# A change to a kernel

A Trainium2 kernel in raw Bass for eight cores. Each change is traced through the code before it is run; then its result is given, and at the end why.

## The inputs

From the reference program:

~~~python
D_MODEL = 1024
BATCH = 4
SEQ = 4096
DEPTH = 1
CONV_DIM = D_MODEL
CONV_GROUPS = 8
CONV_K = 3
MLSTM_HEADS = 4
MLSTM_DQK = 128
MLSTM_DV = 256
MLSTM_DIM = MLSTM_HEADS * MLSTM_DV
CHUNK = 128
D_FF = 2816
N_MOD = 6
EPS = 1e-6
IN_SIZES = (CONV_DIM, CONV_DIM, CONV_DIM,
            MLSTM_HEADS * MLSTM_DQK, MLSTM_HEADS * MLSTM_DQK,
            MLSTM_DIM, MLSTM_DIM, MLSTM_HEADS, MLSTM_HEADS,
            D_MODEL, D_MODEL)
N_IN = 3 * CONV_DIM + 2 * MLSTM_HEADS * MLSTM_DQK + 2 * MLSTM_DIM + 2 * MLSTM_HEADS + 2 * D_MODEL
F_GATE_OFFSET = 3 * CONV_DIM + 2 * MLSTM_HEADS * MLSTM_DQK + 2 * MLSTM_DIM + MLSTM_HEADS
kernel_name = "hybrid_conv_mlstm_adaln_block"
def setup_inputs(seed: int = 0) -> dict:
    key = jax.random.key(seed)
    ks = jax.random.split(key, 20)
    f32 = jnp.float32
    nrm = lambda k, shape, scale: jax.random.normal(k, shape, f32) * scale
    b_in = nrm(ks[6], (DEPTH, N_IN), 0.01)
    f_bias = jnp.linspace(3.0, 6.0, MLSTM_HEADS, dtype=f32)
    b_in = b_in.at[:, F_GATE_OFFSET:F_GATE_OFFSET + MLSTM_HEADS].add(f_bias)
    return {
        "x": nrm(ks[0], (BATCH, SEQ, D_MODEL), 1.0),
        "c": nrm(ks[1], (BATCH, D_MODEL), 1.0),
        "w_ada": nrm(ks[2], (DEPTH, D_MODEL, N_MOD * D_MODEL), 0.5 * D_MODEL ** -0.5),
        "b_ada": nrm(ks[3], (DEPTH, N_MOD * D_MODEL), 0.01),
        "g_norm_mix": 1.0 + nrm(ks[4], (DEPTH, D_MODEL), 0.05),
        "w_in": nrm(ks[5], (DEPTH, D_MODEL, N_IN), D_MODEL ** -0.5),
        "b_in": b_in,
        "conv_mix_w": nrm(ks[7], (DEPTH, CONV_K, CONV_DIM), CONV_K ** -0.5),
        "mlstm_head_g": 1.0 + nrm(ks[8], (DEPTH, MLSTM_HEADS, MLSTM_DV), 0.05),
        "w_proj_conv": nrm(ks[9], (DEPTH, CONV_DIM, D_MODEL), CONV_DIM ** -0.5),
        "w_proj_mlstm": nrm(ks[10], (DEPTH, MLSTM_DIM, D_MODEL), MLSTM_DIM ** -0.5),
        "w_out": nrm(ks[11], (DEPTH, D_MODEL, D_MODEL), D_MODEL ** -0.5),
        "g_norm_ffn": 1.0 + nrm(ks[12], (DEPTH, D_MODEL), 0.05),
        "w_up": nrm(ks[13], (DEPTH, D_MODEL, 2 * D_FF), D_MODEL ** -0.5),
        "conv_ffn_w": nrm(ks[14], (DEPTH, CONV_K, D_FF), CONV_K ** -0.5),
        "w_down": nrm(ks[15], (DEPTH, D_FF, D_MODEL), D_FF ** -0.5),
        "g_final": 1.0 + nrm(ks[16], (D_MODEL,), 0.05),
    }
~~~

## The kernel

This version passes the check below. Parts that the changes do not touch are left out, as marked.

~~~python
import numpy as np
import concourse.bass as bass
import concourse.mybir as mybir
from concourse.bass_utils import run_bass_kernel_spmd
from contextlib import ExitStack
F32 = mybir.dt.float32
BF16 = mybir.dt.bfloat16
AF = mybir.ActivationFunctionType
ALU = mybir.AluOpType
AX = mybir.AxisListType
D = 1024
DFF = 2816
# ... lines 13 to 17 left out
NPF = 16
# ... lines 19 to 29 left out
          [(C0 + i * 128, 128, 3072 + i * 128) for i in range(8)]]
TBS = [[(C0 - HAL, 512), (C0 - HAL + 512, 258), (C0 - HAL + 770, 258)], [(C0, 512), (C0 + 512, 512)]]
GROUPS = {"f": [[[0, 1, 2], [3, 4, 5], [6, 7, 8]], [[0, 1, 2, 3], [4, 5, 6, 7]]],
          "h2": [[[0, 1], [2, 3], [4, 5], [6, 7], [8]], [[0, 1], [2, 3], [4, 5], [6, 7]]]}
NCH = [9, 8]
T0S = [C0 - HAL, C0]
NT = C0 + 1024
XSEQ = [(c * 128, PLAST if c == NPF - 1 else 128) for c in range(NPF)] + [(2048 - HAL, HAL)] + [(2048 + i * 128, 128) for i in range(8)]
PGROUPS = [[0, 1], [2, 3, 4, 5], [6, 7, 8, 9], [10, 11, 12, 13], [14, 15]]
PGROUP_OF = {c: g for g, cs in enumerate(PGROUPS) for c in cs}
XF = [6, 7, 8, 0, 1, 2, 3, 4, 5]
def group_of(kind, st, c):
    return next(g for g, cs in enumerate(GROUPS[kind][st]) if c in cs)
def chunks_in(st, t0, n):
    return [c for c, (a, p, _) in enumerate(CHUNKS[st]) if a < t0 + n and t0 < a + p]
def groups_in(kind, st, t0, n):
    return sorted({group_of(kind, st, c) for c in chunks_in(st, t0, n)})
# ... lines 47 to 53 left out
def mix_orders(st):
    nb, nch = len(TBS[st]), NCH[st]
    fill, at, t = [], {}, 0.0
# ... lines 57 to 63 left out
    for c in range(nch):
        unit("v", c)
        if c == 0:
            fill.append((t, ("G5", st)))
# ... lines 68 to 73 left out
    for j in range(8):
        if st == 0 and j in ADA_AT:
            fill.append((t, ("ada", ADA_AT[j])))
# ... lines 77 to 86 left out
    for c in range(nch):
        m = max(first + c * period, at["v", c, 1] + 3.0)
        late = max(m + 15.0, gates_done + 3.0 + 2.0 * c)
        mem += [(m, ("S", c)), (m + 1.0, ("K", c)), (m + 4.0, ("X", c, 0)), (m + 4.01, ("X", c, 1)), (m + 7.0, ("P", c, 0)), (m + 8.0, ("P", c, 1)),
                (late, ("D", c, 0)), (late + 1.0, ("D", c, 1))]
    pe = [x for _, x in sorted(fill + mem, key=lambda e: e[0])]
    us = {"S": 0.3, "K": 0.3, "X": 0.45, "P": 0.25, "D": 0.25, "v": 1.71, "G5": 0.1, "ada": 2.0}
# ... lines 94 to 97 left out
    act = [(when[x], ("ev",) + x) for x in pe if x[0] in ("o", "x", "gc", "X", "G5")]
    dve = [(when[x], ("ev",) + x) for x in pe if x[0] in ("v", "S", "K", "P", "D", "c", "b", "G5", "ada")]
# ... lines 100 to 109 left out
    order = lambda v: [x for _, x in sorted(v, key=lambda e: e[0])]
    return pe, order(act), order(dve)
MIX = [mix_orders(0), mix_orders(1)]
FSEQ_PE = [("G1", 2), ("G2", 2), ("G3", 2), ("G5", 2), ("M", 0), ("M", 1), ("k", 0, 0), ("k", 1, 0), ("gs", 0), ("k", 2, 0), ("k", 3, 0),
           ("k", 0, 1), ("k", 1, 1), ("k", 2, 1), ("k", 3, 1)]
# ... lines 115 to 121 stand in the diff
        [("G0", 1), ("q", 0), ("G1", 1), ("q", 1), ("G2", 1), ("q", 2), ("G3", 1), ("q", 3), ("G4", 1), ("k", 0), ("k", 1), ("k", 2), ("k", 3)]]
NGC = {0: 9, 1: 8, 2: NPF}
PASSES = [[(0, None), (1, 0), (2, 1), (3, 2), (4, 3)], [(5, 4), (6, 5), (7, 6), (0, 7)]]
OUT_PE = [[("out", 0), ("out", 1), ("out", 2), ("out", 3), ("tr", 0), ("out", 4), ("out", 5), ("tr", 1), ("out", 6), ("out", 7), ("tr", 2), ("out", 8)],
          [("out", 0), ("out", 1), ("out", 2), ("out", 3), ("tr", 0), ("out", 4), ("out", 5), ("tr", 1), ("out", 6), ("out", 7), ("tr", 2)]]
OUT_ACT = [[("sq", 0), ("sq", 1), ("sq", 2), ("sq", 3), ("tr", 0), ("sq", 4), ("sq", 5), ("tr", 1), ("sq", 6), ("sq", 7), ("tr", 2), ("sq", 8)],
           [("sq", 0), ("sq", 1), ("sq", 2), ("sq", 3), ("tr", 0), ("sq", 4), ("sq", 5), ("tr", 1), ("sq", 6), ("sq", 7), ("tr", 2)]]
OUT_DVE = [[("out", 0), ("xn", 0), ("out", 1), ("out", 2), ("xn", 1), ("out", 3), ("xn", 2), ("tr", 0), ("out", 4), ("xn", 3), ("out", 5), ("xn", 4),
            ("tr", 1), ("out", 6), ("xn", 5), ("out", 7), ("xn", 6), ("tr", 2), ("out", 8), ("xn", 7), ("xn", 8)],
           [("out", 0), ("out", 1), ("xn", 0), ("out", 2), ("xn", 1), ("out", 3), ("xn", 2), ("tr", 0), ("out", 4), ("xn", 3), ("out", 5), ("xn", 4),
            ("tr", 1), ("out", 6), ("xn", 5), ("out", 7), ("xn", 6), ("tr", 2), ("xn", 7)]]
# ... lines 133 to 137 left out
def weight_tiles():
    out = {}
    for n in (2, 3):
        out["ada", n] = ("w_ada", n * TW, 8, 512)
    out["k", 0] = ("w_in", IN_K, 8, 512)
    for n in (0, 1):
        out["ada", n] = ("w_ada", n * TW, 8, 512)
    for st in range(2):
# ... lines 146 to 152 left out
        for h in range(2):
            for nm, o in (("x", IN_X), ("c", IN_C), ("b", IN_B)):
                out[nm, st, h] = ("w_in", o + h * TW, 8, 512)
            if st == 0:
                for n in (4 + 2 * h, 5 + 2 * h):
                    out["ada", n] = ("w_ada", n * TW, 8, 512)
# ... lines 159 to 188 left out
    def up(self, fam, *key, n=1):
        self.total[fam] = self.total.get(fam, 0) + n
        self.value[(fam,) + key] = self.total[fam]
        return self.sem(fam), n
    def at(self, fam, *key):
        return self.sem(fam), (1 if self.known is None else self.known[(fam,) + key])
# ... lines 195 to 200 left out
class Banks:
    def __init__(self, known):
        self.known, self.at, self.held, self.n, self.kept = known, {}, {}, 0, set()
    def _own(self, b, name, freed):
        before = self.held.get(b)
# ... lines 206 to 212 left out
        self.at[name] = b
# ... lines 214 to 219 left out
        self.at[name] = b
# ... lines 221 to 223 left out
        self.at[name] = b
        return b, self._own(b, name, freed)
    def of(self, name):
        return 0 if self.known is None else self.known[name]
class Slots:
# ... lines 229 to 235 left out
    def free(self, key, *behind):
        self.order.append((key, behind))
# ... lines 238 to 243 left out
def build(known):
    nc = bass.Bass("TRN2", target_bir_lowering=False)
    K = Ctx()
    K.nc = nc
    dram = lambda name, shape, kind="ExternalInput": nc.dram_tensor(name, list(shape), F32, kind=kind).ap()
    K.dr = {n: dram(n, s) for n, s in (
        ("xin", [4096, D]), ("pcol", [128, NPC]), ("bada_row", [1, 2048]), ("b_row", [1, 1536]), ("g_final", [1, D]),
        ("w_gate", [128, 64]), ("w_ada", [128, 12 * TW]), ("w_in", [128, 16 * TW]), ("w_proj_conv", [128, 2 * TW]),
        ("w_proj_mlstm", [128, 2 * TW]), ("w_out", [128, 2 * TW]), ("w_up_a", [128, 8 * DFF]), ("w_up_g", [128, 8 * DFF]),
        ("w_down", [128, 2 * 22 * 512]))}
    K.dr["y"] = dram("y", [2048, D], kind="ExternalOutput")
    with ExitStack() as es:
        K.T = Tally(nc, es, known and known["sem"])
        K.P = Banks(known and known["bank"])
        K.S = Slots(known and known["slot"])
# ... lines 259 to 264 left out
    return nc, {"sem": K.T.value, "bank": K.P.at, "slot": K.S.order}
# ... lines 266 to 269 left out
    K.identb = sb("identb", [128, 128], BF16)
    K.identf = sb("identf", [128, 128])
    K.maskf = sb("maskf", [128, 128])
    K.onesf = sb("onesf", [128, 128])
    K.onesb = sb("onesb", [128, 128], BF16)
    K.pcol = sb("pcol_t", [128, NPC])
    K.modc = sb("modc", [128, 48])
    K.G1 = sb("G1", [128, 8])
    K.G2 = sb("G2", [128, 8])
    K.bqs = sb("bqs", [128, 4])
    K.scol = sb("scol", [128, 8], BF16)
    K.scolbc = sb("scolbc", [128, 8, 128], BF16)
    K.wgate = sb("wgate", [128, 8, 8], BF16)
    K.gt1bc = sb("gt1bc", [128, D], BF16)
    K.gt2bc = sb("gt2bc", [128, D], BF16)
    K.gfinbc = sb("gfinbc", [128, D])
    K.bvbc = sb("bvbc", [128, D], BF16)
    K.C32 = sb("C32", [128, 4, 257])
    K.Cb = sb("Cb", [128, 4, 257], BF16)
    K.mcarry = sb("mcarry", [1, 4])
    K.uhalo = sb("uhalo", [128, 8, 2])
    K.ahalo = sb("ahalo", [128, NFF, 2])
    K.wslot = [sb(f"wslot{i}", [128, 8, 512], BF16) for i in range(NSLOT)]
    K.xt = [sb(f"xt{i}", [128, D])[:] for i in range(2)]
    K.xnb = [sb(f"xnb{i}", [128, D], BF16) for i in range(4)]
    K.sqj = sb("sqj", [128, D], BF16)
    K.stat = sb("stat", [128, 3 * 72])
    K.sml = [sb(f"sml{i}", [128, 12]) for i in range(2)]
    K.gmt = {n: sb("gm_" + n, [128, 64]) for n in ("abs", "e", "logf", "alpha", "b", "tmp", "wG", "sold", "dmin", "wGp", "wGpr")}
    K.gmr = {n: sb("gr_" + n, [1, 72]) for n in ("arow", "grow", "mb", "mp", "sold")}
    K.acol = sb("gm_acol", [128, 1])
    K.graw = sb("graw", [128, 16, 8])
    K.graws = sb("graws", [128, 9, 8])
    K.grow8 = sb("grow8", [128, 8])
    K.psum = es.enter_context(nc.psum_tensor("psum", [128, 8, 512], F32))
    sizes = {"A": 16640, "B": 16640, "C": 16640, "D": 27744, "E": 16640, "F": 22528}
    flat = sb("arena", [128, sum(sizes.values()) // 4])[:]
# ... lines 307 to 310 left out
    def at(region, o, shape, dt=F32):
        n = 1
        for s_ in shape[1:]:
            n *= s_
        b0 = off[region] + o
        if dt == BF16:
            v = flat[0:shape[0], b0 // 4:b0 // 4 + n // 2].bitcast(BF16)
        else:
            v = flat[0:shape[0], b0 // 4:b0 // 4 + n]
        if len(shape) == 3:
            v = v.rearrange("p (a b) -> p a b", b=shape[2])
        elif len(shape) == 4:
            v = v.rearrange("p (a b c) -> p a b c", b=shape[2], c=shape[3])
        return v
    K.hT = at("A", 0, [128, 8, NTP], BF16)
    K.sgoT = at("B", 0, [128, 8, NTP], BF16)
    K.qT = at("C", 0, [128, 4, NTP], BF16)
    K.kT = at("C", 8320, [128, 4, NTP], BF16)
    K.zT = at("C", 0, [128, 8, NTP], BF16)
    K.ktok = at("D", 0, [128, 9, 512], BF16)
    K.vaug = at("D", 9216, [128, 9, 4, 257], BF16)
    K.ycT = at("E", 0, [128, 8, NTP], BF16)
    K.x1 = at("D", 0, [128, 8, D])
    K.xt = K.xt + [at("C", i * 4096, [128, D]) for i in range(4)] + [at("A", i * 4096, [128, D]) for i in range(3)]
    K.xs = at("F", 0, [128, NTP])
    K.u = at("F", 4160, [128, NTP + 2])
    K.t3 = at("F", 8336, [128, NTP])
    K.sgf = [at("F", 0, [128, NTP]), at("F", 8336, [128, NTP])]
    K.Sm = [at("F", 12512 + i * 1024, [128, 4, 128], BF16) for i in range(2)]
    K.Xs = at("F", 14560, [128, 4, 257])
    K.sg = [at("F", i * 2080, [128, NTP], BF16) for i in range(2)]
    K.zc = [at("F", 4160 + i * 4160, [128, NTP]) for i in range(2)]
    K.badabc = at("F", 18688, [128, 512])
    K.act = ([at("B", j * 2080, [128, NTP], BF16) for j in range(8)] + [at("C", j * 2080, [128, NTP], BF16) for j in range(8)]
             + [at("F", j * 2080, [128, NTP], BF16) for j in range(6)])
    K.as_ = [at("F", 12480 + i * 4168, [128, NTP + 2]) for i in range(2)]
    K.t3f = [at("E", 16640 - 8320 + i * 4160, [128, NTP]) for i in range(2)]
    K.xnp = [at("D", i * 2048, [128, D], BF16) for i in range(13)] + [at("E", i * 2048, [128, D], BF16) for i in range(3)]
    K.kwp = at("B", 0, [128, 16, 512], BF16)
    K.hTp = [at("F", i * 8192, [128, 8, 512], BF16) for i in range(2)]
    K.MT = at("F", 0, [128, 8, 512], BF16)
    K.nsb = at("F", 16384, [128, 512])
    K.shn = [at("F", 18432 + i * 2048, [128, 512]) for i in range(2)]
    K.bkbc = at("E", 3 * 2048, [128, 512], BF16)
    K.shbc = at("E", 3 * 2048 + 1024, [128, 8, 128], BF16)
    K.rmsb = at("F", 16384, [128, NPF, 128], BF16)
    K.xnb = [t[:] for t in K.xnb] + [at("F", 8192 + i * 2048, [128, D], BF16) for i in range(4)] + [at("E", 9216, [128, D], BF16)]
# ... lines 358 to 361 left out
    K.wv = wv
    K.row = lambda n, c, w=1: K.gmr[n][0:1, c * 4:(c + w) * 4]
    names = ([("p", c) for c in range(NPF)] + [("f", st, i) for st in range(2) for i in range(NCH[st])]
             + [("h2", st, c) for st in range(2) for c in range(NCH[st])] + [("y", st, c) for st in range(2) for c in range(8)])
    K.stat_of = {n: i * 3 for i, n in enumerate(names)}
# ... lines 367 to 369 left out
    K.xnb_of, K.xnb_before, held = {}, {}, {}
    for name, i in seq:
        K.xnb_of[name] = i
        K.xnb_before[name] = held.get(i)
        held[i] = name
    K.xt_of, K.xt_before, held = {}, {}, {0: ("f", 0, 3), 1: ("f", 0, 4)}
    for n, name in enumerate([("r", 0, 0)] + [("f", 1, c) for c in range(8)]):
        K.xt_of[name] = n % 2
        K.xt_before[name] = held.get(n % 2)
# ... lines 379 to 384 left out
    kind, st, c = name
# ... lines 386 to 390 left out
def pe_program(K):
    pe, T, P, S, psum = K.nc.tensor, K.T, K.P, K.S, K.psum
# ... lines 393 to 402 left out
    def ada_cols(n):
        w = weights(("ada", n))
        b, olds = P.take(("ada", n), "dve_out")
        freed(olds)
        for cb in range(4):
            for k in range(8):
                ins = pe.matmul(psum[:, b, cb:cb + 1], lhsT=w[:, k, cb * 128:(cb + 1) * 128], rhs=K.scol[:, k:k + 1], start=(k == 0), stop=(k == 7))
        ins.then_inc(*T.up("psum", "ada", n))
    def ada_bcast(n):
# ... lines 412 to 416 left out
        ins.then_inc(*T.up("psum", "ada", n))
    def ada(n):
# ... lines 419 to 446 left out
    def unit_h(kind, name, st, key, col0, freed_by, blocks=None):
# ... lines 448 to 452 left out
    def prefix_keys(c):
# ... lines 454 to 464 left out
        ins.then_inc(*T.up("psum", "kp", c))
# ... lines 466 to 470 left out
        ins.then_inc(*T.up("psum", "gp", c))
    def shift_rows():
        pe.wait_ge(*T.at("shbc", 1))
        for k in range(8):
            ins = pe.matmul(psum[:, 7, NPF * 8:NPF * 8 + 8], lhsT=K.shbc[:, k, :], rhs=K.wgate[:, k, :], start=(k == 0), stop=(k == 7))
        ins.then_inc(*T.up("psum", "row8"))
        w = weights(("k", 0))
        b, olds = P.take(("row",), "dve_out")
        freed(olds)
        for k in range(8):
            ins = pe.matmul(psum[:, b, :], lhsT=K.shbc[:, k, :], rhs=w[:, k, :], start=(k == 0), stop=(k == 7))
        ins.then_inc(*T.up("psum", "row"))
# ... lines 483 to 492 left out
    def gate_step(kind, st):
# ... lines 494 to 512 left out
        elif kind == "G5":
# ... lines 514 to 516 left out
            pe.matmul(psum[:, b4, 0:ng], lhsT=K.onesf[0:1, :], rhs=K.row("mp", 0, NGC[st]), start=True, stop=True).then_inc(*T.up("psum", "g4", st))
            if st < 2:
# ... lines 519 to 521 left out
                pe.matmul(psum[:, b5, 0:ng], lhsT=K.onesf[0:1, :], rhs=K.row("sold", 0, NGC[st]), start=True, stop=True).then_inc(*T.up("psum", "g5", st))
# ... lines 523 to 528 left out
        P.kept = set(took.values())
# ... lines 530 to 545 left out
        P.kept = set()
# ... lines 547 to 590 left out
    def mem_A(st, c):
# ... lines 592 to 597 left out
        ins.then_inc(*T.up("psum", "S", st, c))
# ... lines 599 to 712 left out
    def up(st):
        nb = len(TBS[st])
        for kind, j, part in UPSEQ[st]:
            if kind == "tr":
                h2_group(st, j)
                continue
            blocks = (range(1), range(1, nb), range(nb))[part]
            key = ("u" + kind, st, j // 4)
            unit_h("h2", key[:1] + (st, j), st, key, (j % 4) * 128, "act_out" if kind == "a" else "dve_out", blocks)
            if part > 0 and (j % 4 == 3 or j == NFF - 1):
                S.free(key, "psum", *key[:1], st, j, nb - 1)
    def down(st):
        main = [c for c in range(NCH[st]) if CHUNKS[st][c][1] == 128]
        for i in range(2):
# ... lines 727 to 739 left out
            for s in range(3):
                S.free(("dn", st, i, s), "psum", "dn", st, i, main[-1])
    pe.wait_ge(*T.at("scol", 0))
    for n in (2, 3):
        ada_cols(n)
        S.free(("ada", n), "psum", "ada", n)
    P.keep(7, ("gp",), "dve_out")
# ... lines 747 to 750 left out
    for g, cs in enumerate(PGROUPS):
        for c in cs:
            if 0 < g < len(PGROUPS) - 1 and c in cs[-2:]:
                prefix_group(g + 1, cs[-2:].index(c))
            prefix_keys(c)
# ... lines 756 to 765 stand in the diff
            front(0, i)
        elif kind == "gs":
            stage_gates(0)
        elif kind == "M":
            prefix_state(PASSES[i], FRONT_M if i == 1 else {})
        elif kind == "k":
# ... lines 772 to 774 left out
    S.free(("k", 0), "psum", "k", 0, 3, 2)
    for st in range(2):
        if st == 1:
            stage_gates(1)
        for kind, i in KSEQ[st]:
            if kind in "qk":
                unit_h("f", (kind, st, i), st, (kind, st), i * 128, "act_out")
                if i == 3:
                    S.free((kind, st), "psum", kind, st, 3, len(TBS[st]) - 1)
# ... lines 784 to 792 left out
def act_program(K):
# ... lines 794 to 809 left out
    def prefix_group(g):
        n = sum(XSEQ[c][1] for c in PGROUPS[g])
        if g >= 2:
            act.wait_ge(*T.at("psum", "gp", PGROUPS[g - 2][-1]))
        for k in (0, 3, 6):
            act.activation(out=K.hTp[g % 2][:, k, 0:n], in_=psum[:, P.of(("tr", "p", g, k)), 0:n], func=AF.Identity, scale=K.G1[:, k:k + 1])._wait_ge(
# ... lines 816 to 825 left out
    def evac(name, st, i, out, func, **kw):
        t0, n = TBS[st][i]
        act.activation(out=out[:, t0:t0 + n], in_=psum[:, P.of(name + (i,)), 0:n], func=func, **kw)._wait_ge(*T.at("psum", *name, i)).then_inc(*T.up("act_out", *name, i))
# ... lines 829 to 834 left out
    def gate_step(kind, st):
# ... lines 836 to 840 left out
        elif kind == "G1":
            act.activation(out=gr["grow"][:, 0:ng], in_=psum[0:1, P.of(("g1", st)), 0:ng], func=AF.Copy)._wait_ge(*T.at("psum", "g1", st)).then_inc(*T.up("act_out", "g1", st))
        elif kind == "G3":
            act.activation(out=gr["arow"][:, 0:ng], in_=psum[0:1, P.of(("g3", st)), 0:ng], func=AF.Copy)._wait_ge(*T.at("psum", "g3", st)).then_inc(*T.up("act_out", "g3", st))
        elif kind == "G4" and st < 2:
            act.activation(out=K.row("sold", 0, NGC[st]), in_=K.row("sold", 0, NGC[st]), func=AF.Exp)._wait_ge(*T.at("gate", "sold_in", st)).then_inc(*T.up("gate_act", "sold", st))
        elif kind == "G5":
# ... lines 848 to 850 left out
            act.activation(out=gm["sold"][:, 0:ng], in_=psum[:, P.of(("g5", st)), 0:ng], func=AF.Copy)._wait_ge(*T.at("psum", "g5", st)).then_inc(*T.up("act_out", "g5", st))
            act.activation(out=gm["wG"][:, 0:ng], in_=gm["tmp"][:, 0:ng], func=AF.Exp)._wait_ge(*T.at("gate", "tmp", st)).then_inc(*T.up("wG", st))
            act.activation(out=gm["dmin"][:, 0:ng], in_=gm["b"][:, 0:ng], func=AF.Exp, scale=-1.0)._wait_ge(*T.at("dve_out", "g4", st)).then_inc(*T.up("dmin", st))
    def prefix_state(accs):
        for _, fb in accs:
            if fb is None:
                act.activation(out=K.nsb, in_=psum[:, P.of(("Mn",)), :], func=AF.Copy)._wait_ge(*T.at("psum", "Mn")).then_inc(*T.up("act_out", "Mn"))
# ... lines 858 to 862 left out
    def need(*evs):
        for ev in evs:
            if T.new("act", ev):
                act.wait_ge(*ev)
# ... lines 867 to 965 left out
    def up(st):
        nb = len(TBS[st])
        for kind, j, part in UPSEQ[st]:
            if kind == "tr":
                h2_group(st, j)
            elif kind == "a":
                up_a(st, j, (range(1), range(1, nb), range(nb))[part])
# ... lines 973 to 989 left out
    for kind, i, *part in FSEQ_ACT:
# ... lines 991 to 993 left out
        elif kind == "f":
            if i == 0:
                act.wait_ge(*T.at("xn", "f", 0, 2))
# ... lines 997 to 999 left out
        elif kind == "k":
            if (i, part) == (0, [0]):
                act.wait_ge(*T.at("xn", "f", 0, 8))
# ... lines 1003 to 1020 left out
def dve_program(K):
# ... lines 1022 to 1029 left out
    def ada_cols(n):
        dve.tensor_tensor(out=modc[:, n * 4:n * 4 + 4], in0=psum[:, P.of(("ada", n)), 0:4], in1=pcol[:, PC_ADA + n * 4:PC_ADA + n * 4 + 4],
                          op=ALU.add)._wait_ge(*T.at("psum", "ada", n)).then_inc(*T.up("dve_out", "ada", n))
    def ada_bcast(n):
        dst, half = (K.gt1bc, n - 4) if n < 6 else (K.gt2bc, n - 10)
        dve.wait_ge(*T.at("bada", n))
        dve.tensor_tensor(out=dst[:, half * 512:(half + 1) * 512], in0=psum[:, P.of(("ada", n)), :], in1=K.badabc, op=ALU.add)._wait_ge(*T.at("psum", "ada", n)).then_inc(
            *T.up("dve_out", "ada", n))
    def need(*evs):
        for ev in evs:
            if T.new("dve", ev):
                dve.wait_ge(*ev)
    def ada(n):
        (ada_bcast if n in (4, 5, 10, 11) else ada_cols)(n)
    def gain(n, behind):
        dst, sc0, g0 = ((K.G1, 8, PC_GMIX), (K.G2, 32, PC_GFFN))[n - 1]
        dve.scalar_tensor_tensor(out=dst[:], in0=modc[:, sc0:sc0 + 8], scalar=1.0, in1=pcol[:, g0:g0 + 8], op0=ALU.add, op1=ALU.mult)._wait_ge(*T.at("dve_out", "ada", behind)).then_inc(
            *T.up("gain", n))
    def rstd(name, p):
        s = K.stat_of[name]
        dve.reciprocal(out=K.stat[0:p, s + 2:s + 3], in_=K.stat[0:p, s + 1:s + 2])._wait_ge(*T.at("sd", *name)).then_inc(*T.up("rs", *name))
        dve.wait_ge(*T.at("rs", *name))
        return K.stat[0:p, s + 2:s + 3]
    def norm(name, src, dst, p, behind=None):
        rs = rstd(name, p)
        if behind is not None:
            dve.wait_ge(*behind)
        dve.tensor_scalar(out=dst, in0=src, scalar1=rs, scalar2=None, op0=ALU.mult).then_inc(*T.up("xn", *name))
# ... lines 1058 to 1060 left out
    def transp(tag, dst, col0, n, G, sh0):
        two = tag[0] == "h2"
        for k in range(8):
# ... lines 1064 to 1066 left out
            b, c = P.of(("tr",) + tag + (last,)), 256 if two and k % 2 else 0
            dve.tensor_scalar(out=dst[:, k, col0:col0 + n], in0=psum[:, b, c:c + n], scalar1=G[:, k:k + 1], scalar2=modc[:, sh0 + k:sh0 + k + 1],
                              op0=ALU.mult, op1=ALU.add)._wait_ge(*T.at("psum", "tr", *tag, last)).then_inc(*T.up("dve_out", "tr", *tag, k))
    def prefix_group(g, half):
        n = sum(XSEQ[c][1] for c in PGROUPS[g])
        if g >= 2:
            need(T.at("psum", "gp", PGROUPS[g - 2][-1]))
        for k in ((1, 2), (4, 5, 7))[half]:
            dve.tensor_scalar(out=K.hTp[g % 2][:, k, 0:n], in0=psum[:, P.of(("tr", "p", g, k)), 0:n], scalar1=K.G1[:, k:k + 1], scalar2=None,
                              op0=ALU.mult)._wait_ge(*T.at("psum", "tr", "p", g, k)).then_inc(*T.up("dve_out", "tr", "p", g, k))
# ... lines 1077 to 1079 left out
    def front(st, g):
        c0, n = group_cols("f", st, g)
        transp(("f", st, g), K.hT, c0, n, K.G1, SH1)
    def h2_group(st, g):
        c0, n = group_cols("h2", st, g)
        transp(("h2", st, g), K.hT, c0, n, K.G2, SH2)
    def prefix_keys(c):
        p = XSEQ[c][1]
        rs = K.stat[0:p, K.stat_of["p", c] + 2:K.stat_of["p", c] + 3]
        need(T.at("rs", "p", c))
        dve.tensor_scalar(out=K.kwp[0:p, c, :], in0=psum[0:p, P.of(("kp", c)), :], scalar1=rs, scalar2=None, op0=ALU.mult)._wait_ge(
            *T.at("psum", "kp", c)).then_inc(*T.up("dve_out", "kp", c))
    def rs_of(c0, c1, p):
        a = K.stat_of["p", 0]
        return K.stat[0:p, a + c0 * 3:a + c1 * 3].rearrange("p (c s) -> p c s", s=3)[:, :, 2:3]
    def shift_cols(h):
        dve.tensor_copy(out=K.shbc[:, 4 * h:4 * h + 4, :], in_=modc[:, SH1 + 4 * h:SH1 + 4 * h + 4].rearrange("p (k o) -> p k o", o=1).to_broadcast([128, 4, 128]))._wait_ge(
            *T.at("dve_out", "ada", h)).then_inc(*T.up("shbc", h))
    def prefix_gates():
        b = 0 if P.known is None else 7
        dve.tensor_tensor(out=K.grow8[:], in0=psum[:, b, NPF * 8:NPF * 8 + 8], in1=pcol[:, PC_BG:PC_BG + 8], op=ALU.add)._wait_ge(*T.at("psum", "row8")).then_inc(
            *T.up("grow8"))
        for c0, c1, p in ((0, NPF - 1, 128), (NPF - 1, NPF, PLAST)):
            ins = dve.tensor_tensor(out=K.graw[0:p, c0:c1, :], in0=psum[0:p, b, c0 * 8:c1 * 8].rearrange("p (c g) -> p c g", g=8),
                                    in1=rs_of(c0, c1, p).to_broadcast([p, c1 - c0, 8]), op=ALU.mult)
        ins.then_inc(*T.up("dve_out", "gp"))
        dve.wait_ge(*T.at("dve_out", "gp"))
        need(T.at("grow8"))
        for c0, c1, p in ((0, NPF - 1, 128), (NPF - 1, NPF, PLAST)):
            ins = dve.tensor_tensor(out=K.graw[0:p, c0:c1, :], in0=K.graw[0:p, c0:c1, :],
                                    in1=K.grow8[0:p, :].rearrange("p (o g) -> p o g", o=1).to_broadcast([p, c1 - c0, 8]), op=ALU.add)
        ins.then_inc(*T.up("graw"))
    def key_row():
        dve.wait_ge(*T.at("bk"))
        dve.tensor_tensor(out=K.bkbc, in0=psum[:, P.of(("row",)), :], in1=K.bkbc, op=ALU.add)._wait_ge(*T.at("psum", "row")).then_inc(*T.up("dve_out", "row"))
    def gate_evac(raw, b, c0, c1, p):
        return dve.tensor_tensor(out=raw[0:p, c0:c1, :], in0=psum[0:p, b, c0 * 8:c1 * 8].rearrange("p (c g) -> p c g", g=8),
                                 in1=pcol[0:p, PC_BG:PC_BG + 8].rearrange("p (o g) -> p o g", o=1).to_broadcast([p, c1 - c0, 8]), op=ALU.add)
    def stage_gates(st):
        b = P.of(("gs", st))
# ... lines 1120 to 1125 left out
    def gate_step(kind, st):
        nch = NGC[st]
        ng = nch * 4
        gm, gr, row = K.gmt, K.gmr, K.row
# ... lines 1130 to 1132 left out
        def chain(ins, *what):
            ins.then_inc(*T.up("row", *what, st))
            dve.wait_ge(*T.at("row", *what, st))
        if kind == "G0":
            dve.scalar_tensor_tensor(out=v("abs"), in0=fg, scalar=-1.0, in1=fg, op0=ALU.mult, op1=ALU.max)._wait_ge(*(T.at("graw") if st == 2 else T.at("dve_out", "gs", st))).then_inc(*T.up("gate", "abs", st))
# ... lines 1138 to 1145 left out
        elif kind == "G2":
            dve.tensor_reduce(out=K.acol[0:ng, :], in_=psum[0:ng, P.of(("g2", st)), 0:128], axis=AX.X, op=ALU.max)._wait_ge(*T.at("psum", "g2", st)).then_inc(*T.up("gate", "g2", st))
# ... lines 1148 to 1162 left out
        elif kind == "G4":
            dve.wait_ge(*T.at("act_out", "g3", st))
            chain(dve.tensor_copy(out=row("mb", 0), in_=K.mcarry[:]), "b", 0)
            for c in range(nch):
                chain(dve.tensor_tensor(out=row("mp", c), in0=row("mb", c), in1=row("arow", c), op=ALU.max), "m", c)
                chain(dve.tensor_tensor(out=row("mb", c + 1), in0=row("mp", c), in1=row("grow", c), op=ALU.add), "b", c + 1)
                if st == 0 and c == 0:
                    chain(dve.tensor_scalar(out=row("mb", 1), in0=row("mb", 1), scalar1=pcol[0:1, PC_FLAG:PC_FLAG + 1], scalar2=None, op0=ALU.mult), "f")
            dve.tensor_copy(out=K.mcarry[:], in_=row("mb", nch)).then_inc(*T.up("gate", "mp", st))
            if st == 1:
                dve.wait_ge(*T.at("psum", "g5", 0))
            dve.tensor_tensor(out=row("sold", 0, nch), in0=row("mb", 0, nch), in1=row("mp", 0, nch), op=ALU.subtract).then_inc(*T.up("gate", "sold_in", st))
            dve.wait_ge(*T.at("gate_act", "sold", st))
            if st == 0:
                dve.tensor_scalar(out=row("sold", 1), in0=row("sold", 1), scalar1=pcol[0:1, PC_FLAG:PC_FLAG + 1], scalar2=None, op0=ALU.mult).then_inc(
                    *T.up("sold_row", st))
            else:
                dve.tensor_copy(out=K.mcarry[:], in_=row("mb", nch)).then_inc(*T.up("sold_row", st))
        elif kind == "G5":
            b4 = P.of(("g4", st))
            ins = dve.tensor_tensor(out=gm["tmp"][:, 0:ng], in0=gm["alpha"][:, 0:ng], in1=psum[:, b4, 0:ng], op=(ALU.add if st == 2 else ALU.subtract))._wait_ge(*T.at("psum", "g4", st))
# ... lines 1184 to 1187 left out
            dve.tensor_tensor(out=gm["b"][:, 0:ng], in0=gm["b"][:, 0:ng], in1=psum[:, b4, 0:ng], op=ALU.add)._wait_ge(*T.at("dve_out", "g0", st)).then_inc(*T.up("dve_out", "g4", st))
    def key_weights():
        dve.wait_ge(*T.at("wGp"))
        for c0, c1, p in ((0, NPF - 1, 128), (NPF - 1, NPF, PLAST)):
            v = lambda n: K.gmt[n][0:p, c0 * 4:c1 * 4].rearrange("p (c h) -> p c h", h=4)
            ins = dve.tensor_tensor(out=v("wGpr"), in0=v("wGp"), in1=rs_of(c0, c1, p).to_broadcast([p, c1 - c0, 4]), op=ALU.mult)
        ins.then_inc(*T.up("wGpr"))
        dve.wait_ge(*T.at("wGpr"))
    def weigh_keys(c):
        p = XSEQ[c][1]
        dve.tensor_tensor(out=heads(K.kwp[0:p, c, :], 128), in0=heads(K.kwp[0:p, c, :], 128), in1=over_heads(K.gmt["wGpr"][0:p, c * 4:c * 4 + 4], 128, p),
                          op=ALU.mult)._wait_ge(*T.at("row_add", c)).then_inc(*T.up("kwg", c))
    def prefix_state(accs):
        for _, fb in accs:
            if fb is None:
                continue
            dve.wait_ge(*T.at("shn", fb))
            dve.scalar_tensor_tensor(out=K.MT[:, fb, :], in0=psum[:, P.of(("M", fb)), :], scalar=K.G1[:, fb:fb + 1], in1=K.shn[fb % 2],
                                     op0=ALU.mult, op1=ALU.add)._wait_ge(*T.at("psum", "M", fb)).then_inc(*T.up("dve_out", "M", fb))
    def ones_v(st):
# ... lines 1208 to 1214 left out
    def state():
        dve.tensor_copy(out=K.C32[:, :, 256:257], in_=psum[:, P.of(("sn",)), 0:4].rearrange("p (h o) -> p h o", o=1))._wait_ge(*T.at("psum", "sn")).then_inc(*T.up("dve_out", "sn"))
        dve.wait_ge(*T.at("dve_out", "sn"))
        for h in range(4):
            dve.scalar_tensor_tensor(out=K.C32[:, h, 0:256], in0=K.bvbc[:, h * 256:(h + 1) * 256], scalar=K.C32[:, h, 256:257], in1=psum[:, P.of(("sC", h)), 0:256],
                                     op0=ALU.mult, op1=ALU.add)._wait_ge(*T.at("psum", "sC", h)).then_inc(*T.up("dve_out", "sC", h))
    def values(st, c, half):
        p = CHUNKS[st][c][1]
        dve.tensor_tensor(out=K.vaug[0:p, c, 2 * half:2 * half + 2, 0:256], in0=heads(psum[0:p, P.of(("v", st, c, half)), :], 256),
                          in1=heads(K.bvbc[0:p, half * 512:(half + 1) * 512], 256), op=ALU.add)._wait_ge(
            *T.at("psum", "v", st, c, half)).then_inc(*T.up("dve_out", "v", st, c, half))
    def mem_K(st, c):
        p = CHUNKS[st][c][1]
        dve.tensor_tensor(out=heads(K.ktok[0:p, c, :], 128), in0=heads(psum[0:p, P.of(("K", st, c)), :], 128),
                          in1=over_heads(K.gmt["wG"][0:p, c * 4:c * 4 + 4], 128, p), op=ALU.mult)._wait_ge(*T.at("psum", "K", st, c)).then_inc(*T.up("dve_out", "K", st, c))
    def mem_S(st, c):
        p = CHUNKS[st][c][1]
        if c >= 2:
            need(T.at("psum", "X", st, c - 2, 1))
        need(T.at("psum", "S", st, c))
        for h in range(4):
            ins = dve.scalar_tensor_tensor(out=K.Sm[c % 2][0:p, h, 0:p], in0=psum[0:p, P.of(("S", st, c)), h * 128:h * 128 + p],
                                           scalar=K.gmt["wG"][0:p, c * 4 + h:c * 4 + h + 1], in1=K.maskf[0:p, 0:p], op0=ALU.mult, op1=ALU.mult)
        ins.then_inc(*T.up("dve_out", "S", st, c))
    def mem_P(st, c, pair):
        need(T.at("Cb", st, c))
        for h in (pair * 2, pair * 2 + 1):
            dve.scalar_tensor_tensor(out=K.C32[:, h, :], in0=K.C32[:, h, :], scalar=K.gmt["sold"][:, c * 4 + h:c * 4 + h + 1],
                                     in1=psum[:, P.of(("P", st, c, h)), 0:257], op0=ALU.mult, op1=ALU.add)._wait_ge(
                *T.at("psum", "P", st, c, h)).then_inc(*T.up("dve_out", "P", st, c, h))
    def mem_d4(st, c):
# ... lines 1246 to 1248 left out
        dve.scalar_tensor_tensor(out=d4.rearrange("p (h o) -> p h o", o=1), in0=den, scalar=-1.0, in1=den, op0=ALU.mult, op1=ALU.max)._wait_ge(
# ... lines 1250 to 1252 left out
    def mem_f4(st, c):
# ... lines 1254 to 1257 left out
        dve.tensor_tensor(out=f4, in0=f4, in1=d4, op=ALU.mult)._wait_ge(*T.at("f4a", st, c)).then_inc(*T.up("f4", st, c))
    def mem_D(st, c, half):
# ... lines 1260 to 1262 left out
        dve.tensor_tensor(out=sgo, in0=psum[:, P.of(("D", st, c, half)), :].rearrange("p (k t) -> p k t", k=4)[:, :, 0:p], in1=sgo, op=ALU.mult)._wait_ge(
            *T.at("psum", "D", st, c, half)).then_inc(*T.up("dve_out", "D", st, c, half))
    def mix(st):
        nb, t0_ = len(TBS[st]), T0S[st]
        for kind, *a in MIX[st][2]:
# ... lines 1268 to 1271 left out
            elif kind == "sgo":
                j, = a
                dve.tensor_scalar(out=K.sgoT[:, j, t0_:NT], in0=K.sgf[j % 2][:, t0_:NT], scalar1=col(PC_GH + j), scalar2=None, op0=ALU.mult)._wait_ge(
# ... lines 1275 to 1281 left out
            elif kind == "u_out":
                j, = a
                if st == 0:
                    dve.tensor_scalar(out=K.u[:, 2 + t0_:2 + t0_ + HAL], in0=K.u[:, 2 + t0_:2 + t0_ + HAL], scalar1=flag, scalar2=None, op0=ALU.mult)._wait_ge(
                        *T.at("dve_out", "c", st, j, 0)).then_inc(*T.up("u_flag", j))
                dve.tensor_copy(out=K.uhalo[:, j, :], in_=K.u[:, NT:NT + 2])._wait_ge(*T.at("dve_out", "c", st, j, nb - 1)).then_inc(*T.up("uh", st, j))
            elif kind == "taps":
# ... lines 1289 to 1291 left out
                dve.scalar_tensor_tensor(out=K.t3[:, t0_:NT], in0=K.u[:, 1 + t0_:NT + 1], scalar=col(cw + 1), in1=K.t3[:, t0_:NT], op0=ALU.mult, op1=ALU.add)._wait_ge(
                    *T.at("tap2", st, j)).then_inc(*T.up("tap1", st, j))
                dve.scalar_tensor_tensor(out=K.t3[:, t0_:NT], in0=K.u[:, t0_:NT], scalar=col(cw), in1=K.t3[:, t0_:NT], op0=ALU.mult, op1=ALU.add)._wait_ge(
# ... lines 1295 to 1310 left out
            elif a[0] == "c":
# ... lines 1312 to 1314 left out
                dve.scalar_tensor_tensor(out=K.u[:, 2 + t0:2 + t0 + n], in0=psum[:, P.of(("c", st, j, i)), 0:n], scalar=col(PC_B + 16 + j),
                                         in1=K.xs[:, t0:t0 + n], op0=ALU.add, op1=ALU.mult)._wait_ge(*T.at("psum", "c", st, j, i)).then_inc(
                    *T.up("dve_out", "c", st, j, i))
            elif a[0] == "b":
# ... lines 1319 to 1321 left out
                dve.scalar_tensor_tensor(out=K.ycT[:, j, t0:t0 + n], in0=psum[:, P.of(("b", st, j, i)), 0:n], scalar=col(PC_B + 8 + j),
                                         in1=K.t3[:, t0:t0 + n], op0=ALU.add, op1=ALU.mult)._wait_ge(*T.at("psum", "b", st, j, i)).then_inc(
                    *T.up("dve_out", "b", st, j, i))
    def gate_out(st, i):
# ... lines 1326 to 1328 left out
        dve.tensor_tensor(out=w, in0=w, in1=K.gt1bc[:, i * 512:(i + 1) * 512].rearrange("p (o n) -> p o n", o=1).to_broadcast([128, 8, 512]),
                          op=ALU.mult)._wait_ge(*T.at(f"w{K.S.place[key]}", *key)).then_inc(*T.up("gated", *key))
    def gate_down(st, i, s):
# ... lines 1332 to 1334 left out
        dve.tensor_tensor(out=w, in0=w, in1=K.gt2bc[:, i * 512:(i + 1) * 512].rearrange("p (o n) -> p o n", o=1).to_broadcast([128, KS[s][1], 512]),
                          op=ALU.mult)._wait_ge(*T.at(f"w{K.S.place[key]}", *key)).then_inc(*T.up("gated", *key))
    def merge(st):
        for j in range(8):
            sg, zc = K.sg[j % 2], K.zc[j % 2]
            for i, (t0, n) in enumerate(TBS[st]):
                dve.wait_ge(*T.at("act_out", "gc", st, j, i))
                dve.tensor_tensor(out=zc[:, t0:t0 + n], in0=psum[:, P.of(("pc", st, j, i)), 0:n], in1=sg[:, t0:t0 + n], op=ALU.mult)._wait_ge(*T.at("psum", "pc", st, j, i)).then_inc(
# ... lines 1343 to 1345 left out
            for i, (t0, n) in enumerate(TBS[st]):
                dve.wait_ge(*T.at("act_out", "gm", st, j, i))
                dve.tensor_tensor(out=sg[:, t0:t0 + n], in0=psum[:, P.of(("pm", st, j, i)), 0:n], in1=sg[:, t0:t0 + n], op=ALU.mult)._wait_ge(*T.at("psum", "pm", st, j, i)).then_inc(
                    *T.up("dve_out", "pm", st, j, i))
                dve.tensor_tensor(out=K.zT[:, j, t0:t0 + n], in0=sg[:, t0:t0 + n], in1=zc[:, t0:t0 + n], op=ALU.add)._wait_ge(*T.at("dve_out", "pm", st, j, i)).then_inc(*T.up("z", st, j, i))
# ... lines 1351 to 1358 left out
    def out_proj(st):
        for kind, c in OUT_DVE[st]:
# ... lines 1361 to 1367 left out
            for i in range(2):
                need(T.at(f"r{c}", st, c))
                v = dst[:, i * 512:(i + 1) * 512]
                dve.tensor_tensor(out=v, in0=psum[0:CHUNKS[st][c][1], P.of(("out", st, c, i)), :], in1=v, op=ALU.add)._wait_ge(
                    *T.at("psum", "out", st, c, i)).then_inc(*T.up("dve_out", "out", st, c, i))
    def up_a(st, j, blocks):
# ... lines 1374 to 1381 left out
        if st == 0 and blocks[0] == 0:
            dve.tensor_scalar(out=a_s[:, 2 + t0_:2 + t0_ + HAL], in0=a_s[:, 2 + t0_:2 + t0_ + HAL], scalar1=flag, scalar2=None, op0=ALU.mult).then_inc(
# ... lines 1384 to 1387 left out
        dve.scalar_tensor_tensor(out=t3[:, e0:e1], in0=a_s[:, 1 + e0:1 + e1], scalar=col(cw + 1), in1=t3[:, e0:e1], op0=ALU.mult, op1=ALU.add)._wait_ge(*T.at("tapf2", st, j, blocks[-1])).then_inc(
            *T.up("tapf1", st, j, blocks[-1]))
        dve.scalar_tensor_tensor(out=t3[:, e0:e1], in0=a_s[:, e0:e1], scalar=col(cw), in1=t3[:, e0:e1], op0=ALU.mult, op1=ALU.add)._wait_ge(*T.at("tapf1", st, j, blocks[-1])).then_inc(
            *T.up("taps_f", st, j, blocks[-1]))
    def up_g(st, j, blocks):
        nb = len(TBS[st])
        t3 = K.t3f[j % 2]
        for i in blocks:
            t0, n = TBS[st][i]
            need(T.at("silu", st, j, 0 if j < 2 and i == 0 else nb - 1))
            dve.tensor_tensor(out=K.act[j][:, t0:t0 + n], in0=psum[:, P.of(("ug", st, j, i)), 0:n], in1=t3[:, t0:t0 + n], op=ALU.mult)._wait_ge(
                *T.at("psum", "ug", st, j, i)).then_inc(*T.up("dve_out", "ug", st, j, i))
    def up(st):
        nb = len(TBS[st])
        for kind, j, part in UPSEQ[st]:
            if kind == "tr":
                h2_group(st, j)
                continue
            blocks = (range(1), range(1, nb), range(nb))[part]
            if kind == "a":
                up_a(st, j, blocks)
            else:
                up_g(st, j, blocks)
                if j in GATE_AT:
                    gate_down(st, 0, GATE_AT[j])
    def down(st):
        main = [c for c in range(NCH[st]) if CHUNKS[st][c][1] == 128]
        for i in range(2):
            for n, c in enumerate(main):
                ci = c - (1 - st)
                xv = K.x1[:, ci, :]
                dve.tensor_tensor(out=xv[:, i * 512:(i + 1) * 512], in0=psum[:, P.of(("dn", st, i, c)), :], in1=xv[:, i * 512:(i + 1) * 512], op=ALU.add)._wait_ge(*T.at("psum", "dn", st, i, c)).then_inc(
                    *T.up("dve_out", "dn", st, i, c))
                if i == 1:
                    name = ("y", st, ci)
                    rs = rstd(name, 128)
                    if st == 0 and ci == 0:
                        dve.wait_ge(*T.at("gfin"))
                    dve.scalar_tensor_tensor(out=xv, in0=xv, scalar=rs, in1=K.gfinbc[:], op0=ALU.mult, op1=ALU.mult).then_inc(*T.up("y", st, ci))
# ... lines 1427 to 1442 left out
    dve.tensor_scalar(out=K.bqs[:], in0=pcol[:, PC_B + 24:PC_B + 28], scalar1=QS, scalar2=None, op0=ALU.mult)._wait_ge(*T.at("pcol")).then_inc(*T.up("bqs"))
    dve.tensor_copy(out=K.scolbc[:], in_=K.scol[:].rearrange("p (k o) -> p k o", o=1).to_broadcast([128, 8, 128]))._wait_ge(*T.at("scol", 0)).then_inc(*T.up("scolbc"))
    for n in (2, 3):
        ada_cols(n)
    gain(1, 3)
    dve.wait_ge(*T.at("gain", 1))
    for c in PGROUPS[0]:
        rstd(("p", c), XSEQ[c][1])
    prefix_group(0, 0)
    prefix_group(0, 1)
    for g, cs in enumerate(PGROUPS):
        for c in cs:
            if 0 < g < len(PGROUPS) - 1 and c in cs[-2:]:
                prefix_group(g + 1, cs[-2:].index(c))
            prefix_keys(c)
        if g == 0:
            prefix_group(1, 0)
            prefix_group(1, 1)
# ... lines 1461 to 1469 stand in the diff
            norm_xnb(("f", 0, i), K.xt[XF[i]][0:CHUNKS[0][i][1], :], CHUNKS[0][i][1])
        elif kind == "f":
# ... lines 1472 to 1479 stand in the diff
            weigh_keys(i)
        elif kind == "M":
            prefix_state(PASSES[i])
        else:
            gate_step(kind, i)
# ... lines 1485 to 1505 left out
def pool_program(K):
    pool, T, S, dr = K.nc.gpsimd, K.T, K.S, K.dr
    def weights(n):
        key = WORDER[n]
        name, t, kc, ncol = WT[key]
        i = S.place[key]
        if S.before(n) is not None:
            pool.wait_ge(*T.at(*S.before(n)))
        pool.dma_start(out=K.wslot[i][:].rearrange("p k n -> p (k n)")[:, 0:kc * ncol], in_=dr[name][:, t:t + kc * ncol], max_dma_last_dim=8192).then_inc(
            *T.up(f"w{i}", *key, n=16))
    def prefix_x(c):
        row0, p = XSEQ[c]
        pool.dma_start(out=K.xnp[c][0:p, :], in_=dr["xin"][row0:row0 + p, :]).then_inc(*T.up(f"xp{c}", n=16))
# ... lines 1519 to 1521 left out
    prefix_x(0)
    prefix_x(1)
    weights(2)
    pool.wait_ge(*T.at("pool0", "i"))
    pool.affine_select(out=K.identf[:], in_=K.identf[:], pattern=[[-1, 128]], compare_op=ALU.is_equal, fill=0.0, base=0, channel_multiplier=1).then_inc(
        *T.up("identf"))
    pool.memset(K.maskf[:], 1.0).then_inc(*T.up("pool0", "m"))
    pool.wait_ge(*T.at("pool0", "m"))
# ... lines 1530 to 1539 stand in the diff
    for n in (5, 6, 7):
        weights(n)
    pool.dma_start(out=K.bvbc[:], in_=dr["b_row"][:, 512:1536].partition_broadcast(128)).then_inc(*T.up("bv", n=16))
    pool.wait_ge(*T.at("sd", "p", NPF - 1))
    for c in range(NPF):
        p, a = XSEQ[c][1], K.stat_of["p", c] + 1
        ins = pool.tensor_scalar(out=K.rmsb[0:p, c, :], in0=K.onesf[0:p, :], scalar1=K.stat[0:p, a:a + 1], scalar2=None, op0=ALU.mult)
    ins.then_inc(*T.up("rmsb"))
    pool.wait_ge(*T.at("dve_out", "row"))
    for c in range(NPF):
        p = XSEQ[c][1]
        pool.tensor_tensor(out=K.kwp[0:p, c, :], in0=K.kwp[0:p, c, :], in1=K.bkbc[0:p, :], op=ALU.add).then_inc(*T.up("row_add", c))
    for n in range(8, len(WORDER)):
        weights(n)
def sp_program(K):
    sp, T, dr = K.nc.sync, K.T, K.dr
    def load_residual(st, c):
        _, p, row0 = CHUNKS[st][c]
        ci = c - (1 - st)
        if ci < 0:
            sp.wait_ge(*T.at("xn", "f", 0, 3))
# ... lines 1561 to 1568 left out
    def load_front(c):
# ... lines 1570 to 1572 left out
        sp.wait_ge(*(T.at("xn", "h2", 0, 0) if before[0] == "r" else T.at("xn", *before)))
        sp.dma_start(out=K.xt[i][0:p, :], in_=dr["xin"][row0:row0 + p, :]).then_inc(*T.up(f"x{i}", "f", 1, c, n=16))
    def bada(n, before):
# ... lines 1576 to 1578 left out
        else:
            sp.wait_ge(*T.at("dve_out", "ada", before))
# ... lines 1581 to 1586 left out
    sp.wait_ge(*T.at("xn", "f", 0, 8))
# ... lines 1588 to 1665 left out
~~~

## The check

Each version is built for the chip and then run in the instruction-level simulator with its race detector on. The run must end, and the outputs must be finite and agree with the reference within bounds. A version can fail by a data race, a semaphore race, a deadlock, NaN or inf, wrong values, a read of memory that it has not written, or a refusal by the build. The simulator fills memory that was never written with NaN and refuses most reads of bytes that still belong to an earlier tile.

## Change 1, to the kernel above

~~~diff
--- before.py
+++ after.py
@@ -115,7 +115,7 @@
 FRONT_M = {2: (0, 0), 4: (0, 1), 6: (1, 0), 8: (1, 1), 10: (2, 0), 12: (2, 1)}
 FSEQ_ACT = [("xn", 0), ("xn", 1), ("G0", 2), ("xn", 2), ("G1", 2), ("xn", 3), ("G3", 2), ("xn", 4), ("xn", 5), ("G5", 2), ("xn", 6), ("xn", 7), ("xn", 8),
             ("M", 0), ("f", 0), ("f", 1), ("f", 2), ("M", 1), ("k", 0, 0), ("k", 1, 0), ("k", 2, 0), ("k", 3, 0), ("k", 0, 1), ("k", 1, 1), ("k", 2, 1), ("k", 3, 1)]
-FSEQ_DVE = ([("G0", 2), ("G1", 2), ("xn", 0), ("G2", 2), ("row", 0), ("xn", 1), ("G4", 2), ("G5", 2)] + [("kw", c) for c in range(4)]
+FSEQ_DVE = ([("G0", 2), ("G1", 2), ("xn", 0), ("G2", 2), ("xn", 1), ("G4", 2), ("G5", 2)] + [("kw", c) for c in range(4)]
             + [e for c in range(4, NPF) for e in ([("kw", c)] + ([("xn", c // 2)] if c % 2 == 0 else []))]
             + [("xn", 8), ("M", 0), ("f", 0), ("f", 1), ("f", 2), ("M", 1), ("gs", 0)])
 KSEQ = [[("G0", 0), ("q", 0), ("G1", 0), ("q", 1), ("G2", 0), ("q", 2), ("G3", 0), ("q", 3), ("G4", 0), ("state", 0)],
@@ -756,10 +756,11 @@
         if g == 0:
             prefix_group(1, 0)
             prefix_group(1, 1)
-    for n in (0, 1):
-        ada_cols(n)
-        S.free(("ada", n), "psum", "ada", n)
-    shift_rows()
+        if g == 2:
+            for n in (0, 1):
+                ada_cols(n)
+                S.free(("ada", n), "psum", "ada", n)
+            shift_rows()
     P.kept = set()
     for kind, i, *part in FSEQ_PE:
         if kind == "f":
@@ -1461,9 +1462,11 @@
         if g + 1 < len(PGROUPS):
             for c in PGROUPS[g + 1]:
                 rstd(("p", c), XSEQ[c][1])
-    for n in (0, 1):
-        ada_cols(n)
-        shift_cols(n)
+        if g == 2:
+            for n in (0, 1):
+                ada_cols(n)
+                shift_cols(n)
+            key_row()
     prefix_gates()
     for kind, i in FSEQ_DVE:
         if kind == "xn":
@@ -1472,8 +1475,6 @@
             front(0, i)
         elif kind == "gs":
             stage_gates(0)
-        elif kind == "row":
-            key_row()
         elif kind == "kw":
             if i == 0:
                 key_weights()
@@ -1530,10 +1531,12 @@
     pool.affine_select(out=K.maskf[:], in_=K.maskf[:], pattern=[[1, 128]], compare_op=ALU.is_ge, fill=0.0, base=0, channel_multiplier=-1).then_inc(
         *T.up("maskf"))
     pool.dma_start(out=K.wgate[:].rearrange("p k n -> p (k n)"), in_=dr["w_gate"]).then_inc(*T.up("wgate", n=16))
-    for c in range(2, NPF):
+    for c in range(2, 10):
         prefix_x(c)
     weights(3)
     weights(4)
+    for c in range(10, NPF):
+        prefix_x(c)
     pool.dma_start(out=K.bkbc, in_=dr["b_row"][:, 0:512].partition_broadcast(128)).then_inc(*T.up("bk", n=16))
     for i, (_, p, row0) in enumerate(CHUNKS[0]):
         pool.dma_start(out=K.xt[XF[i]][0:p, :], in_=dr["xin"][row0:row0 + p, :]).then_inc(*T.up(f"xf{i}", n=16))
~~~

### Trace

1. The hunks, in order.
   - `FSEQ_DVE` loses `("row", 0)`, so the list no longer calls `key_row` after `("G2", 2)`.
   - PE: `ada_cols(0)`, `ada_cols(1)`, their `S.free` calls and `shift_rows()` move from after the prefix loop to the end of iteration g == 2. They touch wslot, the rotating banks, bank 7 columns 128..135, and semaphores `psum` and `shbc`.
   - DVE: `ada_cols`, `shift_cols` and `key_row` move to the end of g == 2. They touch `modc`, `K.shbc`, `K.bkbc`, and semaphores `dve_out`, `shbc`, `bk`.
   - DVE: the `"row"` branch of the `FSEQ_DVE` loop is removed.
   - Pool: `prefix_x(10..15)` now comes after `weights(3)` and `weights(4)`, and before the `bk` DMA.

2. Arena bytes. `K.bkbc` is at E 6144..7167 and `K.shbc` at E 7168..9215. The last three `xnp` tiles are at E 0..6143 and the ninth `xnb` tile starts at E 9216. `kwp` is at B 0 and takes 16 * 1024 = 16384 bytes, while B has 16640. The earlier writes to `shbc` and `bkbc` therefore meet no `xnp` tile that is still in use. Closed by `K.xnp = ... [at("E", i * 2048, ...) for i in range(3)]`.

3. PE against Pool order: can PE at g == 2 wait for a load that waits for PE?
   - `PGROUPS[2]` is [6, 7, 8, 9]. At c = 8 and c = 9 the loop calls `prefix_group(3, 0)` and `prefix_group(3, 1)`, which use chunks 10..13.
   - Pool issues x loads 2..9, then `weights(3)`, `weights(4)`, then 10..15. `prefix_x` has no wait.
   - `weights(3)` and `weights(4)` can wait only through `S.before`. The slots PE frees first are `("ada", 2)` and `("ada", 3)`, released before the prefix loop begins. Neither depends on chunk 10.
   - Pool therefore reaches all x loads and the `bk` DMA. No cycle is visible.

4. PE against DVE at g == 2.
   - PE: keys 6..9, `ada_cols(0)`, `ada_cols(1)`, then `pe.wait_ge(*T.at("shbc", 1))`, the row8 matmuls and the row matmuls.
   - DVE: `prefix_keys(6..9)`, `rstd` of 10..13, `ada_cols(0)`, `shift_cols(0)`, `ada_cols(1)`, `shift_cols(1)`, then `key_row`.
   - `shift_cols(h)` waits for `dve_out ada h`, the increment of the instruction just before it, and gives `shbc h`. PE then passes and increments `psum row`, which `key_row` awaits. `bk` comes from a DMA already queued.
   - The `rstd` calls need `sd` of 10..13, which rests on ACT and on loads already issued. ACT's statistics code is left out, but the diff does not alter it.
   - The chain runs forward on both sides.

5. Bank 7. `shift_rows` writes columns 128..135 with `start=(k == 0)` between the gate groups of chunk 9 and chunk 10. The Trainium skill's PSUM page says that a first matmul clears the written-bits of the bank in the quadrants it writes, but not the data. The question is whether a gate group is open then. The lines of `prefix_keys` that form it are partly left out, but it ends with `ins.then_inc(*T.up("psum", "gp", c))` before the function returns, so groups 0..9 are complete and later ones come after. DVE reads bank 7 only in `prefix_gates`, after the loop. The row8 value waits there untouched, guarded by the `psum row8` wait.

6. Readers of `dve_out row`. `key_row` ends with `.then_inc(*T.up("dve_out", "row"))`. Pool uses it:
   `pool.wait_ge(*T.at("dve_out", "row"))`, then for c in 0..15
   `pool.tensor_tensor(out=K.kwp[0:p, c, :], in0=K.kwp[0:p, c, :], in1=K.bkbc[0:p, :], op=ALU.add)`.
   The writer of `K.kwp[0:p, c, :]` is DVE in `prefix_keys(c)`, which increments `dve_out` with key `kp, c`. Pool has no wait keyed `kp`. For chunks 10 to 15 its only order after those writes can come from the threshold of `dve_out row`.

7. That threshold in each version. `Tally.up` gives the running total of a family in program order.
   - Before: `key_row` came from `FSEQ_DVE`, after the loop over all five groups. The count for `row` lay above that of `kp` 0..15, so one wait covered every row of `kwp`.
   - After: `row` follows `kp 9` and the two `ada` increments. `prefix_keys(10)`..`prefix_keys(15)` come in iterations g == 3 and g == 4, so their counts are higher than `row`.
   - c = 0: `kp 0` is below `row`; ordered.
   - c = 9: `kp 9` is just below `row`; ordered.
   - c = 10: `kp 10` is above `row`; not ordered.
   - c = 15: `kp 15` is above `row`; not ordered.

8. Could another Pool wait cover chunks 10..15? The Pool lines from the `bk` DMA to the add loop are printed.
   - `pool.wait_ge(*T.at("sd", "p", NPF - 1))` waits for ACT's root of the statistics of chunk 15. That value serves `rstd` and is computed from x, before and apart from the evacuation of `kp 15`. It does not follow DVE's writes to `kwp` for chunks 10 to 15.
   - `weights(6)` and `(7)` can wait on a freed slot. The first four keys freed are ada 2, 3, 0 and 1, all before `prefix_keys(10)` on PE. The fifth, `("k", 0)`, is freed only behind `("psum", "k", 0, 3, 2)`, far later in the PE program. That work rests on `prefix_state`, which needs keys weighed after `row_add`, so a wait on it here would have hung the starting kernel.
   - The `rmsb` writes carry no wait besides `sd`.
   So nothing printed orders Pool's add of chunk 10 or later after DVE's write.

9. The opposite order: does DVE wait for Pool before writing `kwp[10]`? `prefix_keys` waits for `rs` and `psum kp c`, neither fed by `row_add`. `weigh_keys` waits for `row_add c`, but that is after both accesses. Pool's read and write of `kwp` rows 10..15 and DVE's write of the same bytes have no order in either direction. If Pool comes first, it reads bytes that DVE has not yet written there, and DVE then overwrites the sum. If DVE comes first, the values are right by timing only.

10. Remaining places. `FSEQ_DVE` no longer holds a `"row"` entry, so removing its branch does not let one fall through to `gate_step`. `key_row`'s operands (one PSUM input, one SBUF input, SBUF output) are unchanged. `xf` loads stay behind `bk` on Pool. These close.

11. Weighing. The moved `shift_rows` and `key_row` are sound in themselves, and no deadlock appears. The fault is the lowered meaning of `dve_out row`: Pool's single wait used to stand for all sixteen `kwp` evacuations and now stands for ten. The missing order holds on every schedule and concerns six rows of `kwp`. A read of unwritten bytes or NaN is possible on some timings but ranks lower than the unordered pair. The forecast is a data race between Pool's `row_add` and DVE's `prefix_keys` evacuation, from chunk 10 on.

Verdict before the run: it fails with a data race (chance of passing: 4 in 100).

### Result

The version failed with a data race.

~~~text
RaceCondition: Single-core race (core 0)
READ(arena) without proper synchronization with prior op WRITE(arena) which is DVE instruction #65, but this READ is only synchronized with DVE instructions through #64.
Prior Instruction I-10270 : DVE TensorScalarPtr wait:S[s_psum]>=59 out=[dt.bfloat16@arena_set+13440:[[58416, 128], [1, 512]]] in=[dt.float32@psum_set+2560:[[4096, 128], [1, 512]], dt.float32@stat_set+32:[[216, 128], [1, 1]]] op0=AluOpType.mult reverse0=False op1=AluOpType.bypass reverse1=False apply_transpose=False is_tensor_scalar_addr=False is_scalar_tensor_tensor=False is_tensor_tensor_scan=False negate_second_output=False  update:S[s_dve_out]++1
Current Instruction I-12208 :  PL TensorTensor out=[dt.bfloat16@arena_set+13440:[[58416, 128], [1, 512]]] in=[dt.bfloat16@arena_set+13440:[[58416, 128], [1, 512]], dt.bfloat16@arena_set+41904:[[58416, 128], [1, 512]]] op=AluOpType.add  update:S[s_row_add]++1
~~~

## Trying a fix

Steps 6 to 8 found this fault: the Pool `row_add` TensorTensor I-12208 reads `arena_set+13440`, which is `K.kwp` chunk 10, while its `dve_out row` wait covers DVE only through #64; I-10270, #65, is `prefix_keys(10)`. Pool needs each `kp` count. Likewise `prefix_gates` waits only for `row8`, now before `gp` 10 to 15.

~~~diff
--- before.py
+++ after.py
@@ -1099,4 +1099,5 @@
     def prefix_gates():
         b = 0 if P.known is None else 7
+        dve.wait_ge(*T.at("psum", "gp", NPF - 1))
         dve.tensor_tensor(out=K.grow8[:], in0=psum[:, b, NPF * 8:NPF * 8 + 8], in1=pcol[:, PC_BG:PC_BG + 8], op=ALU.add)._wait_ge(*T.at("psum", "row8")).then_inc(
             *T.up("grow8"))
@@ -1552,4 +1553,5 @@
     for c in range(NPF):
         p = XSEQ[c][1]
+        pool.wait_ge(*T.at("dve_out", "kp", c))
         pool.tensor_tensor(out=K.kwp[0:p, c, :], in0=K.kwp[0:p, c, :], in1=K.bkbc[0:p, :], op=ALU.add).then_inc(*T.up("row_add", c))
     for n in range(8, len(WORDER)):
~~~

Every Pool add now follows DVE's write of its own chunk, and DVE reads bank 7 only after PE's last gate group; `kp 15` alone did not cover `gp 15`. Both waits look backward to work that needs neither `row_add` nor `graw`, so no cycle appears. No memory or increment is added. The remaining risk is another order that the late `row` or `row8` supplied in a left-out line. Chance of passing: 86 in 100.

The patched version passed the check.

The run confirms that the patch removes the reported race, which is the part of the `kp` wait on Pool, and that the two waits bring no deadlock; the version was not run on a chip. The patch cures the fault: each `row_add` gains its own producer's count, and for chunks 0 to 9 `dve_out row` already gave that order. All the moves of the change stay. No run tested the `prefix_gates` wait alone, so only the code shows its need. No other printed place calls for a mend.

## Why change 1 failed

The rule comes from the code: a wait on a counted semaphore covers only the increments up to its threshold, and `Tally.up` numbers a family in program order. Before the change `key_row` ran from `FSEQ_DVE`, after all sixteen `prefix_keys`, so Pool's one threshold covered every row.

A chip could be harmed: the Trainium skill's architecture page says engines synchronise only through semaphores, so Pool could read `kwp` before DVE writes it and the key row would be lost.

The trace in hindsight. The forecast was right, with the real cause; steps 7 and 8 decided it. Step 5 stops short: the `psum row8` wait still guards the row8 value itself, but no longer the gate groups of chunks 10 to 15 that `prefix_gates` reads from the same bank. Step 11 is therefore false in "sound in themselves". DVE's last earlier `psum` wait is `kp` 15, whose increment is printed before that of `gp` 15, so `prefix_gates` may read bank 7 while PE still writes chunk 15. The message does not name this second race, and no run showed it by itself. The patched version closes it with `dve.wait_ge(*T.at("psum", "gp", NPF - 1))`. Step 8's reading of freed slots rests partly on left-out `Slots` lines. The first result settles that no other Pool wait covers chunk 10.

To carry over. When a producer with a counted semaphore is moved earlier, list every wait on its count, and check each earlier access that the wait used to cover only because the producer came last; here that was `dve_out row` for `kwp` and `psum row8` for bank 7.
